# A change to a kernel

A Trainium2 kernel in raw Bass. Each change is traced through the code before it is run; then its result is given, and at the end why.

## The inputs

From the reference program:

~~~python
D_MODEL = 1024
BATCH = 1
SEQ = 256
DEPTH = 2
CTX_LEN = 256
GRID_W = 64
EPS = 1e-6
BR_WIDTH = D_MODEL // 2
N_BRANCH = 3
DA_SUB = 64
DA_VDIM = 2 * DA_SUB
DA_HEADS = BR_WIDTH // DA_VDIM
DA_QK = DA_HEADS * 2 * DA_SUB
BLOCK_Q = 128
ROPE_BASE = 10000.0
ROPE_NF = DA_SUB // 4
HY_WIDTH = BR_WIDTH
HY_SHORT = 3
HY_BANDS = 16
HY_EMB = 1 + 2 * HY_BANDS
HY_HIDDEN = 64
HY_TARGET = 1e-2
HY_FAST_DECAY = 0.3
HY_SLOW_DECAY = 1.5
HY_MIN_DECAY = math.log(HY_TARGET) / HY_SLOW_DECAY
HY_MAX_DECAY = math.log(HY_TARGET) / HY_FAST_DECAY
GM_WIDTH = BR_WIDTH
GM_GROUPS = 8
GM_CHUNK = 128
COL_K = 0
COL_V = COL_K + DA_QK
COL_Q = COL_V + BR_WIDTH
COL_GA = COL_Q + DA_QK
COL_HY = COL_GA + BR_WIDTH
COL_GB = COL_HY + 3 * HY_WIDTH
COL_GM = COL_GB + BR_WIDTH
COL_GC = COL_GM + 2 * GM_WIDTH
COL_MG = COL_GC + BR_WIDTH
COL_END = COL_MG + N_BRANCH * D_MODEL
DEPTH_2 = 1
HEAD_DIM = 64
ROPE_DIM = HEAD_DIM // 4
ROPE_THETA = 500000.0
NORM_EPS = 1e-6
ATTN_SCALE = HEAD_DIM ** -0.5
def setup_inputs(seed=0):
    out = dict(first_inputs(seed))
    for name, value in second_inputs(seed + 1).items():
        if name != "x":
            out[name + "_2"] = value
    return out
def setup_inputs(seed=0):
    import zlib
    import numpy as np
    out = dict(_drawn_inputs(seed))
    spreads = {}
    factors = {'ada_b': 2.77,
     'da_lambda': 6.628,
     'da_subln': 5.5,
     'hy_short_b': 3.892,
     'gm_ln_g': 8.0,
     'gm_ln_b': 8.0,
     'gm_bs': 3.044,
     'nsa_q_gain_2': 6.534,
     'nsa_kc_gain_2': 8.0,
     'nsa_ks_gain_2': 8.0,
     'nsa_kw_gain_2': 8.0,
     'nsa_pe_k_2': 8.0,
     'nsa_pe_v_2': 3.997,
     'moba_q_gain_2': 6.482,
     'moba_k_gain_2': 7.4,
     'g_ple_2': 3.849}
    for name, (base, spread) in spreads.items():
        noise = np.random.default_rng([zlib.crc32(name.encode()), seed]).standard_normal(out[name].shape)
        drawn = base * np.exp(spread * noise) if base else spread * noise
        out[name] = __import__('jax').numpy.asarray(drawn.astype(out[name].dtype))
    for name, factor in factors.items():
        out[name] = (out[name] * factor).astype(out[name].dtype)
    return out
~~~

## The kernel

This version passes the check below. Parts that the changes do not touch are left out, as marked.

~~~python
import math
import numpy as np
import concourse.bass as bass
from concourse import mybir
F32 = mybir.dt.float32
F32R = mybir.dt.float32r
I32 = mybir.dt.int32
ACT = mybir.ActivationFunctionType
ALU = mybir.AluOpType
AXX = mybir.AxisListType.X
P = 128
D = 1024
KT = D // P
TOK = 256
ALL = 2 * TOK
BR = 512
BT = BR // P
HEADS = 4
DEPTH = 2
EPS = 1e-6
RAW = 4
SPLIT = 4
AHEAD = 2
AHEAD_HI = 3
PARTS = (0, 2, 6, 8)
FILL = [1] * 7 + [2], [1] * 8
LN_FILL = [[3, 3, 3, 3], [3, 3]]
EARLY_SEL = 10
KEPT_SEL = 6
CROSS_SUMS = (18, 20, 22, 24, 25, 27, 29, 31)
CROSS_SQ = ((0, 1, 2, 3, 4), (5,), (6, 7), ())
# ... lines 32 to 38 stand in the diff
ROPE = ((0, 3), (3, 6), (6, 8))
D_FF = 2816
FT = D_FF // P
NCMP = 15
NEG = -1e30
TWO_PI = 2.0 * math.pi
MAGIC = 1.5 * 2.0 ** 23
CONST_0 = [("cond", P, KT * 32)]
CONST_A = [("ident", P, P), ("mean_all", P, P), ("eps", P, 1), ("zero", P, 1), ("ones", P, 1), ("mean_col", P, 15 + P),
           ("ada_b0", P, 24), ("ada_b1", P, 24), ("norm_pre0", P, 8), ("norm_pre1", P, 8), ("norm_post0", P, 8), ("norm_post1", P, 8),
           ("subln0", P, 1), ("subln1", P, 1), ("lambda", P, 512)]
CONST_B = [("hy_z", 33, TOK)] + [(f"hy_{n}{l}", r, c) for l in range(DEPTH) for n, r, c in
           (("w1", 33, 64), ("b1", 64, 1), ("w2", 64, 64), ("b2", 64, 1), ("freq", 64, 2), ("sw", P, 48), ("bias", P, 4))] + \
          [("rope", P, ALL), ("perm1", P, P), ("inv_freq", P, 1), ("head_gain", P, 15), ("causal", P, P), ("cmp_add", P, 2 * NCMP),
           ("cmp_any", P, 2), ("cmp_own", 8 * NCMP, 8), ("perm2", P, P), ("head_win", P, 26 + P), ("block_mean", P, P), ("pe_k", P, 16), ("pe_v", P, 16),
           ("g_mix", P, 8), ("g_ffn", P, 8), ("g_ple", P, 8)]
FILTER_COLS = TOK + 64 + 1 + 64 + 1 + 2
QUAD = [(0, 0), (0, 1), (1, 0), (1, 1), (0, 2), (1, 2), (2, 0), (2, 1), (2, 2), (0, 3), (1, 3), (2, 3), (3, 0), (3, 1), (3, 2), (3, 3)] + \
       [(i, k) for k in range(4, KT) for i in (0, 1)] + [(i, k) for i in (2, 3) for k in range(4, KT)]
def pi_parts():
    parts, rest = [], TWO_PI
    for _ in range(3):
        scale = 2.0 ** (8 - math.ceil(math.log2(rest)))
        part = math.floor(rest * scale) / scale
        parts.append(part)
        rest -= part
    return parts + [float(np.float32(rest))]
class Tally:
# ... lines 67 to 184 left out
class Kernel:
# ... lines 186 to 189 left out
    def __init__(self, nc, ins, out):
# ... lines 191 to 197 left out
        M, G = self.M, self.G
# ... lines 199 to 203 left out
    def mark(self, sem, *key):
        self.count[sem] = self.count.get(sem, 0) + 1
        if self.dry:
            assert key not in self.table, key
            self.table[key] = (sem, self.count[sem])
            return None, 1
        assert self.table[key] == (sem, self.count[sem]), key
        return self.sems[sem], 1
    def at(self, *key):
        if self.dry:
            return None, 0
        sem, value = self.table[key]
        return self.sems[sem], value
# ... lines 217 to 222 left out
    def landed(self, name):
        if self.dry:
            return None, 0
        return self.sems["in_" + name], self.table[name]
# ... lines 227 to 233 left out
    def raw_landed(self, t):
        if t < FRONT:
            return self.landed(f"ada{t}")
# ... lines 237 to 246 left out
    def memory(self):
        nc, sb = self.nc, self.sb
        self.G = [nc.alloc_psum_tensor(f"gemm_bank{i}", [P, 512], F32) for i in range(4)]
        self.M = [nc.alloc_psum_tensor(f"misc_bank{i}", [P, 512], F32) for i in range(4)]
# ... lines 251 to 254 left out
        at = nc.sbuf_base
# ... lines 256 to 258 left out
        at = nc.sbuf_base
        self.arena = sb("arena", [P, 24, ALL])
        self.arena_r = nc.alloc_sbuf_tensor_at("arena_r", [P, 24, ALL], F32R, offset=at)
        at = nc.sbuf_base
        self.y = sb("y", [P, 12, ALL])
        self.y_r = nc.alloc_sbuf_tensor_at("y_r", [P, 12, ALL], F32R, offset=at)
        self.tmp = sb("tmp", [P, 5, ALL])
        self.shared = sb("shared", [P, 2048])
        self.stat = sb("stat", [P, 40])
        self.sq_sum = sb("sq_sum", [P, ALL])
# ... lines 269 to 283 left out
        self.const_a = sb("const_a", [P, sum(c for _, _, c in CONST_A)])
        self.const_b = sb("const_b", [P, sum(c for _, _, c in CONST_B)])
        self.c = {}
        for whole, parts in ((self.const_0, CONST_0), (self.const_a, CONST_A), (self.const_b, CONST_B)):
# ... lines 288 to 333 left out
        self.cmp_stat = self.sq_sum[:, 0:32].rearrange("p (s h) -> p s h", s=2)
        self.pair_stat = [self.stat[:, 18 * e:18 * e + 18] for e in range(2)]
# ... lines 336 to 354 left out
    def pe_feature_joined(self, T, bank, hi, lo, begun=None):
        s = 1 if T.kind in ("ffg", "ffu") else 0
        for k in range(KT):
# ... lines 358 to 360 left out
            self.pe.matmul(bank[:, :], hi[:, c], self.hi_lo(k, s), start=(k == 0), stop=False)
            m = self.pe.matmul(bank[:, 0:TOK], lo[:, c], self.hi(k, s), start=False, stop=(k == KT - 1))
# ... lines 363 to 388 left out
    def pe_feature(self, T, bank, hi, lo, begun=None, col=0):
        if T.kind == "wout":
            h_hi, h_lo = ([half[:, k, 0:T.n] for k in range(KT)] for half in (self.mh, self.ml))
        elif T.l:
            h_hi, h_lo = ([half(k, 0) for k in range(KT)] for half in (self.hi, self.lo))
        else:
            h_hi, h_lo = ([half[:, k, 0:T.n] for k in range(KT)] for half in (self.hhi, self.hlo))
        for i in range(KT):
# ... lines 397 to 401 left out
            m = self.three(bank[:, 0:T.n], hi[:, c], lo[:, c], h_hi[k], h_lo[k], i == 0, i == KT - 1)
        return m
    def pe_tiles(self, n):
        for _ in range(n):
            self.pe_tile(self.tiles[self.pe_next])
            self.pe_next += 1
    def pe_tile(self, T):
# ... lines 409 to 416 left out
        if kind == "ada":
# ... lines 418 to 420 left out
            raw, bank = self.raw_tile(T.t), self.ada_bank(T)
# ... lines 422 to 426 left out
            for kk in range(2):
                c = 32 * ((2 * q + kk) % 4)
                m = pe.matmul(bank[c:c + 32, :], self.cond_w[:, 2 * q + kk, :], raw[:, kk * BR:(kk + 1) * BR], start=(q < 2), stop=(q >= 2), tile_position=(0, c))
# ... lines 430 to 508 left out
        if (l, g) in ASIDE:
            b = self.M[3]
            if (l, g) == ASIDE[1]:
                pe.wait_ge(*self.at("turned", *ASIDE[0]))
        else:
            b = self.pe_bank(self.extra["ada", l, g])
        pe.wait_ge(*self.at("rows", l, g))
        for i in range(4):
            m = pe.transpose(b[:, i * P:(i + 1) * P], rows[:, i * P:(i + 1) * P], self.ident)
        m.then_inc(*self.mark("pe_turn", "ada_turn", l, g))
    def ada_bank(self, T):
        return self.M[2] if (T.l, T.j[0]) in ASIDE else self.G[T.use % 4]
    def pe_ff_gate(self, T):
        if T.use >= 4:
            self.pe.wait_ge(*self.at("evac", T.use - 4))
        if T.j == 2:
            self.pe.wait_ge(*self.at("rstd", "g_ffn"))
        return self.M[T.use % 4]
    def pe_sum(self, stage, k, n, first=None, last=None):
        if stage in POOLED:
            if k == KT - 1:
                self.pe_pooled(stage, n)
            return
        first, last = k == 0 if first is None else first, k == KT - 1 if last is None else last
        self.pe.wait_ge(*self.at("sq", stage, k))
        self.pe.matmul(self.sum_bank.get(stage, self.M[0])[:, 0:n], self.c["mean_all"], self.tmp[:, k % 2, 0:n], start=first, stop=last).then_inc(*self.mark("pe_sum", "summed", stage, k))
    def pe_pooled(self, stage, n):
        bank = self.sum_bank.get(stage, self.M[0])[:, 0:n]
        self.pe.wait_ge(*self.at("pooled", stage, KT - 2))
# ... lines 538 to 553 stand in the diff
        pe, c = self.pe, self.c
        hid = self.hid(l)
        if s:
            pe.wait_ge(*self.at("hid", l, 0))
        pe.matmul(self.M[1][0:64, 0:TOK], c[f"hy_w{s + 1}{l}"], hid if s else c["hy_z"], start=True, stop=True).then_inc(*self.mark("pe_filter", "hid_mm", l, s))
    def pe_taps(self, l):
        pe, hid = self.pe, self.hid(l)
        pe.wait_ge(*self.at("hid", l, 1))
        pe.wait_ge(*self.landed(f"hy_w3{l}"))
        for part in range(2):
            for t in range(2):
                if l == 0 and part and t:
                    pe.wait_ge(*self.at("root", "x0", 1))
                pe.matmul(self.tap_bank(l, 2 * part + t)[:, :], hid[:, t::2], self.hy_w3[:, part * BR:(part + 1) * BR], start=True, stop=True).then_inc(*self.mark("pe_filter", "taps_mm", l, 2 * part + t))
    def tap_bank(self, l, i):
        return self.M[i if l else (i + 1) % 4]
    def tap_rows(self, l):
        b = 16 if l else 0
        return self.arena[:, b:b + 4, :], self.arena[:, b + 4:b + 8, :], self.y[:, 0:4, :] if l else self.arena[:, 8:12, :]
    def pe_tap_norm(self, l):
        pe, sq = self.pe, self.tap_rows(l)[1][:, 0, :]
        pe.wait_ge(*self.at("tap_add", l))
        for i in range(BT):
            m = pe.matmul(self.M[l][:, i:i + 1], sq[:, i * P:(i + 1) * P], self.c["ones"], start=True, stop=True)
        m.then_inc(*self.mark("pe_filter", "tap_norm", l))
    def spec_bank(self, l, i):
        if l == 0:
            return self.M[i]
        return self.M[1 + i] if i < 3 else self.G[self.extra["spec", 1] % 4]
    def pe_spec(self, l):
        pe, sd = self.pe, self.tap_rows(l)[2]
        pe.wait_ge(*self.at("tap_root", l))
        pe.wait_ge(*self.at("tap_sd", l))
        pe.wait_ge(*self.landed("dft"))
        for part in range(2):
            for par in range(2):
                if l and part and par:
                    self.pe_bank(self.extra["spec", 1])
                pe.matmul(self.spec_bank(l, 2 * part + par)[:, :], self.dft[:, par, part * P:(part + 1) * P], sd[:, 2 * part + par, :], start=True, stop=True).then_inc(*self.mark("pe_filter", "spec_mm", l, 2 * part + par))
    def pe_front(self):
        pe = self.pe
# ... lines 595 to 604 stand in the diff
    def pe_quad(self):
        pe, n = self.pe, 0
        tiles = self.tiles[FRONT:FRONT + 4]
        for step, (i, k) in enumerate(QUAD):
            T = tiles[i]
            s, c = T.t % SPLIT, slice(k * P, (k + 1) * P)
            if k == 0:
                pe.wait_ge(*self.at("tile_lo", T.t))
                self.pe_bank(T.use)
            if k == n:
                pe.wait_ge(*self.at("h", T.l, k))
                n += 1
            m = self.three(self.G[T.use % 4][:, 0:T.n], self.whi[:, s, c], self.wlo[:, s, c], self.hhi[:, k, 0:T.n], self.hlo[:, k, 0:T.n], k == 0, k == KT - 1)
            if k == KT - 1:
                m.then_inc(*self.mark("tile_used", "used", T.t))
            if step in QUAD_ADA:
                self.pe_tiles(2)
            elif step == QUAD_HIDDEN:
                self.pe_hidden(0, 1)
            elif step in QUAD_TURN:
                self.pe_turn(*ASIDE[QUAD_TURN.index(step)])
        assert self.pe_next == FRONT
        self.pe_next += 4
    def rows(self, l, g):
        return self.front_rows if (l, g) in self.FRONT_GROUPS else self.late_rows
    def half(self, s):
        return slice(s * TOK, (s + 1) * TOK)
    def pe_cross_sum(self, s, k):
        self.pe.wait_ge(*self.at("sq", ("res", 0, s), k))
        self.pe.matmul(self.M[0][:, self.half(s)], self.c["mean_all"], self.tmp[:, k % 2, self.half(s)], start=(k == 0), stop=(k == KT - 1)).then_inc(*self.mark("pe_sum", "summed", ("res", 0, s), k))
# ... lines 635 to 659 left out
    def pe_cross_step(self, T, k, side):
        w, s = slice(k * P, (k + 1) * P), T.t % SPLIT
        return self.three(self.G[T.use % 4][:, self.half(side)], self.whi[:, s, w], self.wlo[:, s, w], self.hi(k, side), self.lo(k, side), k == 0, k == KT - 1)
# ... lines 663 to 670 left out
    def pe_first(self):
# ... lines 672 to 678 left out
        self.pe.wait_ge(*self.landed("const_b"))
# ... lines 680 to 766 left out
    def pe_conv(self, l):
# ... lines 768 to 771 left out
        pe.wait_ge(*self.landed("idft"))
# ... lines 773 to 797 left out
    def pe_gmlp(self, l):
        pe, ntt = self.pe, 2 if l else 4
        vt = self.arena[:, 20:24, :]
        for t in range(ntt):
# ... lines 802 to 805 left out
            if t == 0:
                pe.wait_ge(*self.landed(f"gm_ws{l}"))
                pe.wait_ge(*self.at("conv_y", l, 0 if l else 1, BT - 1))
            for j in range(BT):
                for g in range(2):
                    half = slice(g * 64, g * 64 + 64)
                    m = pe.matmul(self.M[t][half, j * P:(j + 1) * P], vt[:, t, j * P + g * 64:j * P + g * 64 + 64], self.gm_ws[:, 2 * j + g, :], start=True, stop=True, tile_position=(0, g * 64))
            m.then_inc(*self.mark("pe_gmlp", "mix", l, t))
    def pe_block1(self, l):
# ... lines 815 to 831 left out
        for o in range(KT):
# ... lines 833 to 837 left out
            if o:
                self.pe_sum(("out", l), o - 1, n)
# ... lines 840 to 845 left out
        self.pe_sum(("out", l), KT - 1, n)
# ... lines 847 to 852 left out
        for k in range(KT):
            self.pe_sum(("res", l), k, n)
# ... lines 855 to 922 left out
    def pe_pair_values(self, p):
        i, j = divmod(p, 4)
        pe, mm, bank, n = self.pe, self.pe.matmul, self.pair_banks[p % 2][0], i + 1
# ... lines 926 to 929 left out
        for ab, o in enumerate(halves):
            h = 2 * j + ab
            mm(bank[o, 0:P], self.vc_blocks[:, h // 4, h % 4, :], self.PTc[:, i, :], start=True, stop=False)
        for kind in range(2):
            for kt in range(n):
                for ab, o in enumerate(halves):
                    b, c = self.region(p, ab, kind)
                    mm(bank[o, 0:P], self.VS[:, kt, kind * P + ab * 64:kind * P + ab * 64 + 64], self.PT[:, b, c + kt * P:c + (kt + 1) * P], start=False, stop=(kind == 1 and kt == i))
        for kt in range(n):
            for ab, o in enumerate(halves):
                (b, c), hd = self.region(p, ab, 2), (2 * j + ab) * 64
                m = mm(bank[o, P:2 * P], self.VM[:, kt, hd:hd + 64], self.PT[:, b, c + kt * P:c + (kt + 1) * P], start=(kt == 0), stop=(kt == i))
        m.then_inc(*self.mark("pe_att2", "pv2", p))
    def pe_block2(self):
        pe, mm = self.pe, self.pe.matmul
        b = self.M[1]
        pe.wait_ge(*self.landed("head_spread"))
        pe.wait_ge(*self.landed("ck_w2"))
        pe.wait_ge(*self.landed("cv_w2"))
# ... lines 949 to 1007 left out
        for o in range(KT):
            self.pe_tiles(1)
            if o:
                self.pe_sum("g_ffn", o - 1, TOK)
        self.pe_tiles(1)
        self.pe_sum("g_ffn", KT - 1, TOK)
        self.pe_tiles(2 * FT - 1 + FT)
        self.pe_tiles(1)
        for i in range(3):
            self.pe_sum("g_ple", i, TOK)
        self.pe_tiles(1)
        for i in range(3, 7):
            self.pe_sum("g_ple", i, TOK)
# ... lines 1021 to 1023 left out
        self.pe_sum("g_ple", 7, TOK)
# ... lines 1025 to 1040 left out
    def act_sq(self, stage, k, n, src):
        if k >= 2:
            self.act.wait_ge(*(self.at("pooled", stage, max(1, k - 2)) if stage in POOLED else self.at("summed", stage, k - 2)))
        return self.act.activation(self.tmp[:, k % 2, 0:n], src, ACT.Square)
    def act_root(self, stage, n):
        self.act.wait_ge(*self.at("summed", stage, KT - 1))
        self.act.activation(self.tmp[:, 2, 0:n], self.sum_bank.get(stage, self.M[0])[:, 0:n], ACT.Sqrt, bias=self.c["eps"]).then_inc(*self.mark("act_root", "root", stage))
# ... lines 1048 to 1061 left out
    def act_tile(self, T):
# ... lines 1063 to 1099 left out
        elif kind == "hy":
            act.wait_ge(*self.at("used", T.t))
            act.activation(self.arena[:, j, 0:n], b[:, 0:n], ACT.Identity, bias=self.sw[l][:, j, 3:4], scale=self.sw[l][:, j, 1:2]).then_inc(*self.mark("act_hy", "hy_mid", l, j))
# ... lines 1103 to 1125 left out
        elif kind == "wout":
            act.wait_ge(*self.at("used", T.t))
            act.wait_ge(*self.at("mod_gate", l))
            for s in range(n // TOK):
                t = slice(s * TOK, (s + 1) * TOK)
                act.activation(self.branch_out(j, s), b[:, t], ACT.Identity, bias=self.c["zero"], scale=self.mods[l][:, 16 + j, s:s + 1])
            self.act_sq(("out", l), j, n, b[:, 0:n]).then_inc(*self.mark("act_evac", "evac", T.use))
            self.also("sq", ("out", l), j)
        elif kind == "head":
# ... lines 1135 to 1137 left out
            act.activation(self.Z[:, self.SLOTS[j], :], b[:, 0:TOK], ACT.Identity, bias=self.c["zero"], scale=self.c["head_gain"][:, j:j + 1]).then_inc(*self.mark("act_head", "head_z", j))
# ... lines 1139 to 1152 left out
        elif kind == "wout2":
            if j >= 2:
                act.wait_ge(*self.at("pooled", "g_ffn", max(1, j - 2)))
            act.wait_ge(*self.at("evac", T.use))
            act.activation(self.tmp[:, j % 2, 0:TOK], self.x[:, j, 0:TOK], ACT.Square).then_inc(*self.mark("act_sq", "sq", "g_ffn", j))
# ... lines 1158 to 1167 left out
        elif kind == "ffu":
            th = self.tmp[:, T.use % 2, TOK:ALL]
            act.wait_ge(*self.at("used", T.t))
            act.activation(self.tmp[:, 3 + T.use % 2, TOK:ALL], b[:, TOK:ALL], ACT.Copy).then_inc(*self.mark("act_ffn", "ffu_low", j))
            act.wait_ge(*self.at("ffn_mul", j))
            act.activation(self.ah[:, j, :], th, ACT.Copy, scale=0.5).then_inc(*self.mark("act_ffn", "ffn_hi", j))
        elif kind == "pgate":
            act.wait_ge(*self.at("evac", T.use))
            act.activation(self.y[:, j, 0:TOK], self.y[:, j, 0:TOK], ACT.Tanh, scale=0.5).then_inc(*self.mark("act_ple", "ple_tanh", j))
    def act_merged(self, l, k, n):
        self.act.activation(self.mh[:, k, 0:n], self.y[:, k, 0:n], ACT.Copy, scale=0.5).then_inc(*self.mark("act_half", "merged_hi", l, k))
    def kept(self, k):
        return self.arena[:, k if k < KT else k + 8, TOK:ALL]
    def act_hidden(self, l, s):
        self.act.wait_ge(*self.at("hid_arg", l, s))
        self.act.activation(self.hid(l), self.tmp[0:64, 3, TOK:ALL], ACT.Sin).then_inc(*self.mark("act_filter", "hid", l, s))
    def act_tap_sq(self, l):
        act, (taps, sq, _) = self.act, self.tap_rows(l)
        act.wait_ge(*self.at("taps", l))
        for n in range(4):
            act.activation(sq[:, n, :], taps[:, n, :], ACT.Square).then_inc(*self.mark("act_filter", "tap_sq", l, n))
    def act_tap_root(self, l):
        self.act.wait_ge(*self.at("tap_norm", l))
        self.act.activation(self.hy_rs[:], self.M[l][:, 0:BT], ACT.Sqrt, bias=self.c["zero"]).then_inc(*self.mark("act_filter", "tap_root", l))
    def act_kern(self, l, part):
        self.act.wait_ge(*self.at("spec_mm", l, 2 * part + 1))
        self.act.activation(self.odd[:, part, :], self.spec_bank(l, 2 * part + 1)[:, :], ACT.Copy).then_inc(*self.mark("act_filter", "kern_odd", l, part))
        if l and part == 1:
# ... lines 1196 to 1215 stand in the diff
    def act_first(self):
        self.act_tiles(1, split=False)
        self.act_tiles(3)
        self.act_tap_sq(0)
        self.act_tiles(2)
        self.act_tap_root(0)
        self.act_tiles(1)
        for part in range(2):
            self.act_kern(0, part)
        self.act_tiles(1)
        self.act.wait_ge(*self.landed("const_b"))
    def act_exps(self, l, u):
        nkeys, c = self.units(l)[u][0][2], 10 * (u % 2)
        self.act.wait_ge(*self.at("maxima", l, u))
        for m in range(2):
            self.act.activation(self.tmp[:, m, 0:nkeys], self.M[m][:, 0:nkeys], ACT.Exp, bias=self.stat[:, c + 2 + m:c + 3 + m], scale=0.125, accum_out=self.stat[:, c + 4 + m:c + 5 + m]).then_inc(*self.mark("act_exp", "exp", l, u, m))
    def act_attention(self, l):
        act, units = self.act, self.units(l)
        n = len(units)
        self.act_exps(l, 0)
        self.act_tiles(1)
        for u in range(n):
            (q_off, k_off, nkeys), h, i = units[u]
            nkt = nkeys // P
            if l:
                self.act_tiles(FILL[0][u])
            elif u % 2 == 0:
                self.act_hi()
# ... lines 1244 to 1261 left out
        act.activation(self.tmp[:, 2, 0:P], self.M[0][:, 0:P], ACT.Sqrt, bias=self.c["eps"]).then_inc(*self.mark("act_att", "head_root", l))
    def act_conv(self, l):
# ... lines 1264 to 1266 left out
            act.wait_ge(*self.at("u_turned", l, i))
            act.activation(self.arena[:, 12 + i, :], self.M[i][:, :], ACT.Copy).then_inc(*self.mark("act_conv", "ut", l, i))
        self.act_tiles(1)
        for c in range(BT):
            act.activation(self.y[:, 4 + c, 0:seqs * TOK], self.arena[:, 4 + c, 0:seqs * TOK], ACT.Identity, bias=self.c["zero"], scale=self.c[f"hy_bias{l}"][:, c:c + 1]).then_inc(*self.mark("act_conv", "biased", l, c))
        for s in range(seqs):
            for part in range(2):
                act.wait_ge(*self.at("fwd", l, s, part, 1))
                if s:
                    act.wait_ge(*self.at("split", l, s - 1, part))
                act.activation(self.odd[:, part, :], self.M[2 * part + 1][:, :], ACT.Copy).then_inc(*self.mark("act_conv", "odd", l, s, part))
            self.act_tiles(4 if l else 2)
            if s + 1 < seqs:
                self.act_tiles(1)
    def ln_moments(self, ntt):
        return self.stat[:, 20:20 + 2 * ntt].rearrange("p (t v) -> p t v", v=2), self.stat[:, 28:28 + ntt]
    def act_gmlp(self, l):
        act, ntt = self.act, 2 if l else 4
        moments, roots = self.ln_moments(ntt)
        if l == 0:
            self.act_hi()
        act.wait_ge(*self.at("ln_var", l, ntt - 1))
        act.activation(roots, moments[:, :, 1], ACT.Sqrt, bias=self.c["eps"]).then_inc(*self.mark("act_gmlp", "ln_root", l))
        for t in range(ntt - 1):
            self.act_tiles(LN_FILL[l][t])
        if l == 0:
            self.act_tiles(1, split=False)
        self.act_tiles(LN_FILL[l][-1] - (l == 0))
    def act_h(self):
# ... lines 1296 to 1301 stand in the diff
                    self.act.activation(self.lam_e[l][:, 0:2], self.lam_e[l][:, 0:2], ACT.Exp).then_inc(*self.mark("act_mod", "lam_exp", l))
                self.act_tiles(4, split=False)
            if k % 2:
                self.act_h_sum(k)
            self.act.wait_ge(*self.at("h_sum", 0, k))
            t = self.tmp[:, (0, 1, 3, 4)[k % 4], :]
            self.act.activation(self.hhi[:, k, :], t, ACT.Copy).then_inc(*self.mark("act_half", "h_hi", 0, k))
            if k in (1, 2):
                self.act_hi()
    def act_h_sum(self, k):
        act, t = self.act, self.tmp[:, (0, 1, 3, 4)[k % 4], :]
        act.wait_ge(*self.at("normed", k))
        act.wait_ge(*self.at("mod" if k >= KT // 2 else "mod_begun", 0))
        if k >= 4:
            act.wait_ge(*self.at("h", 0, k - 4))
        for s in range(2):
            c = slice(s * TOK, (s + 1) * TOK)
            m = act.activation(t[:, c], self.arena[:, 12 + k, c], ACT.Identity, scale=self.modA[:, k, s:s + 1], bias=self.mods[0][:, k, s:s + 1])
        m.then_inc(*self.mark("act_h", "h_sum", 0, k))
    def act_hn(self, gain):
        for k in range(KT):
            self.act.wait_ge(*self.at("hn_sum", gain, k))
            self.act.activation(self.hi(k, 0), self.tmp[:, (0, 1, 3, 4)[k % 4], 0:TOK], ACT.Copy).then_inc(*self.mark("act_half", "hn_hi", gain, k))
    def act_cross_sq(self, s, k):
        self.act.wait_ge(*self.at("x_new", 0, s, k))
        if k >= 2:
            self.act.wait_ge(*self.at("summed", ("res", 0, s), k - 2))
        self.act.activation(self.tmp[:, k % 2, self.half(s)], self.x[:, k, self.half(s)], ACT.Square).then_inc(*self.mark("act_sq", "sq", ("res", 0, s), k))
    def act_cross_root(self, stage, s):
        self.act.activation(self.tmp[:, 2, self.half(s)], self.M[0][:, self.half(s)], ACT.Sqrt, bias=self.c["eps"]).then_inc(*self.mark("act_root", "root", stage, s))
    def act_cross_h(self, s):
        for k in range(KT):
            self.act.wait_ge(*self.at("h_sum", 1, s, k))
            self.act.activation(self.hi(k, s), self.tmp[:, (0, 1, 3, 4)[k % 4], self.half(s)], ACT.Identity, bias=self.mods[1][:, k, s:s + 1]).then_inc(*self.mark("act_half", "h_hi", 1, s, k))
    def act_cross(self):
        act = self.act
        act.wait_ge(*self.at("summed", ("out", 0), KT - 1))
        for s in range(2):
            self.act_cross_root(("out", 0), s)
# ... lines 1341 to 1346 left out
        act.wait_ge(*self.at("summed", ("res", 0, 0), KT - 1))
        self.act_cross_root(("res", 0), 0)
# ... lines 1349 to 1354 left out
        act.wait_ge(*self.at("summed", ("res", 0, 1), KT - 1))
        self.act_cross_root(("res", 0), 1)
        self.act_cross_h(1)
    def act_block1(self, l):
# ... lines 1359 to 1381 left out
        for o in range(KT):
            if o == 5 - 4 * l:
                act.activation(self.stat[:, 38:39], self.c["eps"], ACT.Sqrt, bias=self.c["zero"])
            self.act_tiles(3 if l == 0 and o in WOUT_ADA else 1)
            if l == 0 and o in (1, 3):
                self.act_hidden(1, o // 2)
# ... lines 1388 to 1393 left out
        for k in range(KT):
            act.wait_ge(*self.at("x_new", l, k))
            self.act_sq(("res", l), k, n, self.x[:, k, 0:n]).then_inc(*self.mark("act_sq", "sq", ("res", l), k))
# ... lines 1397 to 1419 left out
    def act_pair_exps(self, p):
        i, j = divmod(p, 4)
        act, st = self.act, self.pair_stat[p % 2]
        for ab in range(2):
            act.wait_ge(*self.at("maxima2", p, ab))
            for kind in range(3):
                c = 3 * ab + kind
                m = act.activation(self.E[:, ab, kind, 0:P * (i + 1)], self.score(p, ab, kind), ACT.Exp, bias=st[:, c:c + 1], scale=self.factor[:, i, j, ab, kind:kind + 1], accum_out=st[:, 6 + c:7 + c])
# ... lines 1428 to 1432 left out
    def act_block2(self):
# ... lines 1434 to 1456 left out
        act.activation(self.hr, self.M[0][0:32, 0:TOK], ACT.Sqrt, bias=self.c["eps"][0:32, :])
        act.activation(kc_r, b[:, 0:NCMP], ACT.Sqrt, bias=self.c["eps"]).then_inc(*self.mark("act_head", "hr_root"))
# ... lines 1459 to 1478 left out
        act.wait_ge(*self.landed("ple"))
        act.activation(self.ph, self.ple, ACT.Copy).then_inc(*self.mark("act_half", "ple_hi"))
        self.act_tiles(FT)
        for i, o in enumerate(self.DORDER):
            act.wait_ge(*self.at("dacc", o))
            act.activation(self.hi(o, 0), self.x[:, o, 0:TOK], ACT.Copy, scale=self.c["g_ple"][:, o:o + 1]).then_inc(*self.mark("act_half", "hn_hi", "g_ple", o))
            self.act_sq("g_ple", i, TOK, self.x[:, o, 0:TOK]).then_inc(*self.mark("act_sq", "sq", "g_ple", i))
# ... lines 1486 to 1489 left out
    def scalar_program(self):
# ... lines 1491 to 1494 left out
        act.dma_start(self.const_a[:], ins["const_a"]).then_inc(*self.landing("const_a"))
        act.wait_ge(*self.landed("const_0"))
# ... lines 1497 to 1506 left out
    def dve_rstd(self, stage, n):
        self.dve.wait_ge(*self.at("root", stage))
# ... lines 1509 to 1522 left out
    def dve_tile(self, T):
# ... lines 1524 to 1540 left out
        elif kind == "sel":
            br, pair, o = j
            th, acc = self.tmp[:, T.use % 2, 0:n], self.y[:, 2 * pair + o, 0:n]
            dve.wait_ge(*self.at("sel_tanh", T.use))
            if br == 0:
                dve.scalar_tensor_tensor(acc, th, 1.0, b[:, 0:n], ALU.add, ALU.mult).then_inc(*self.mark("dve_evac", "evac", T.use))
            else:
                self.own(dve.scalar_tensor_tensor(th, th, 1.0, b[:, 0:n], ALU.add, ALU.mult))
                dve.tensor_tensor(acc, acc, th, ALU.add).then_inc(*self.mark("dve_evac", "evac", T.use))
            if br == 2 and 2 * pair + o:
                self.dve_merged(l, 2 * pair + o - 1, n)
        elif kind == "term" and l and 4 * j[0] + j[1] < KEPT_SEL:
            dve.wait_ge(*self.at("used", T.t))
            for o in range(2):
                k = 2 * j[1] + o
                acc, th, term = self.y[:, k, 0:n], self.kept(KT * j[0] + k), self.G[(T.use + o) % 4][:, 0:n]
                if j[0] == 0:
                    dve.scalar_tensor_tensor(acc, th, 1.0, term, ALU.add, ALU.mult).then_inc(*self.mark("dve_evac", "evac", T.use + o))
                else:
                    self.own(dve.scalar_tensor_tensor(th, th, 1.0, term, ALU.add, ALU.mult))
                    dve.tensor_tensor(acc, acc, th, ALU.add).then_inc(*self.mark("dve_evac", "evac", T.use + o))
# ... lines 1562 to 1580 left out
                    dve.scalar_tensor_tensor(self.lo(k, 0), self.acc2[:, k, :], 0.5, self.hi(k, 0).bitcast(F32), ALU.mult, ALU.subtract).then_inc(*self.mark("dve_half", "merged", 2, k))
# ... lines 1582 to 1613 left out
        self.dve.scalar_tensor_tensor(self.ml[:, k, 0:n], self.y[:, k, 0:n], 0.5, self.mh[:, k, 0:n].bitcast(F32), ALU.mult, ALU.subtract).then_inc(*self.mark("dve_half", "merged", l, k))
# ... lines 1615 to 1622 left out
        self.dve.scalar_tensor_tensor(self.al[:, f, :], th, 0.5, self.ah[:, f, :].bitcast(F32), ALU.mult, ALU.subtract).then_inc(*self.mark("dve_half", "ffn_lo", f))
    def dve_half(self, gain, k, s):
        self.dve.wait_ge(*self.at("hn_hi", gain, k))
        self.dve.scalar_tensor_tensor(self.lo(k, s), self.x[:, k, 0:TOK], self.c[gain][:, k:k + 1], self.hi(k, s).bitcast(F32), ALU.mult, ALU.subtract).then_inc(*self.mark("dve_half", "hn", gain, k))
    def dve_turned(self, l, g):
        aside = (l, g) in ASIDE
        bank = self.M[3] if aside else self.G[self.extra["ada", l, g] % 4]
        self.dve.wait_ge(*self.at("ada_turn", l, g))
        strips = bank[:, :].rearrange("p (m q s) -> p m s q", m=4, q=4)[:, :, 0:2, :]
# ... lines 1632 to 1649 left out
    def dve_hidden(self, l, s):
        v, c = self.dve, self.c
        arg, k = self.tmp[0:64, 3, TOK:ALL], self.tmp[0:64, 4, 0:TOK]
        v.wait_ge(*self.at("hid_mm", l, s))
        self.own(v.tensor_scalar(arg, self.M[1][0:64, 0:TOK], c[f"hy_b{s + 1}{l}"], c[f"hy_freq{l}"][:, s:s + 1], ALU.add, ALU.mult))
        self.dve_sine(arg, k).then_inc(*self.mark("dve_filter", "hid_arg", l, s))
    def dve_taps(self, l):
        v, a = self.dve, self.tap_rows(l)[0]
        v.wait_ge(*self.landed(f"hy_decay{l}"))
        for i in (2, 0, 1, 3):
            v.wait_ge(*self.at("taps_mm", l, i))
            m = v.tensor_tensor(a[:, i, :], self.tap_bank(l, i)[:, :], self.decay[:, i % 2, :], ALU.mult)
            if i == 2:
                self.own(m)
                v.memset(a[0:1, 2, :], 0.0)
        m.then_inc(*self.mark("dve_filter", "taps", l))
    def dve_tap_add(self, l):
        v, sq = self.dve, self.tap_rows(l)[1]
        v.wait_ge(*self.at("tap_sq", l, 3))
        self.own(v.tensor_tensor(sq[:, 0:2, :], sq[:, 0:2, :], sq[:, 2:4, :], ALU.add))
        v.tensor_tensor(sq[:, 0, :], sq[:, 0, :], sq[:, 1, :], ALU.add).then_inc(*self.mark("dve_filter", "tap_add", l))
    def dve_tap_rs(self, l):
        self.dve.wait_ge(*self.at("tap_root", l))
        self.dve.reciprocal(self.hy_rs[:], self.hy_rs[:]).then_inc(*self.mark("dve_filter", "hy_rs", l))
    def dve_tap_sd(self, l):
        v, (a, _, sd) = self.dve, self.tap_rows(l)
        v.wait_ge(*self.at("taps", l))
        v.tensor_tensor(sd[:, 0:2, :], a[:, 0:2, :], a[:, 2:4, :], ALU.add)
        v.tensor_tensor(sd[:, 2:4, :], a[:, 0:2, :], a[:, 2:4, :], ALU.subtract).then_inc(*self.mark("dve_filter", "tap_sd", l))
    def dve_kern(self, l):
        v = self.dve
        for part, k in enumerate((self.kre, self.kim)):
            even, odd = self.spec_bank(l, 2 * part)[:, :], self.odd[:, part, :]
            v.wait_ge(*self.at("spec_mm", l, 2 * part))
            v.wait_ge(*self.at("kern_odd", l, part))
            v.tensor_tensor(k[:, 0, :], even, odd, ALU.add)
            if part:
                m = v.scalar_tensor_tensor(k[:, 1, :], even, -1.0, odd, ALU.mult, ALU.add)
# ... lines 1688 to 1709 stand in the diff
        v.wait_ge(*self.landed("ctx"))
        self.dve_normed(0, 2)
        self.dve_tiles(FRONT, split=False)
        self.dve_turned(0, 2)
        self.dve_mod_half(0)
        self.dve_next = FRONT
    def dve_lambdas(self):
        v = self.dve
        for l in range(DEPTH):
            v.wait_ge(*self.at("lam_exp", l))
            e = self.lam_e[l]
            self.own(v.tensor_tensor(e[:, 2:3], e[:, 1:2], e[:, 0:1], ALU.subtract))
            v.tensor_scalar(e[:, 3:4], e[:, 2:3], -(0.8 - 0.6 * math.exp(-0.3 * l)), None, ALU.add).then_inc(*self.mark("dve_mod", "lam", l))
    def dve_first(self):
        self.dve_tiles(2, split=False)
        self.dve_tiles(1)
        self.dve_taps(0)
        self.dve_tiles(1)
        self.dve_tap_sd(0)
        self.dve_tiles(1)
        self.dve_tap_add(0)
        self.dve_tap_rs(0)
        self.dve.wait_ge(*self.landed("const_b"))
    def dve_trig(self, i, part):
        v, arg, k = self.dve, self.tmp[:, 3, 0:TOK], self.tmp[:, 4, 0:TOK]
        if part == 0:
            v.wait_ge(*(self.at("trig", 0) if i else self.landed("pos")))
            self.own(v.tensor_copy(k, self.pos[:]))
# ... lines 1738 to 1749 left out
    def dve_maxima(self, l, u):
        v, nkeys, c, st = self.dve, self.units(l)[u][0][2], 10 * (u % 2), self.stat
# ... lines 1752 to 1755 left out
    def dve_attention(self, l):
        v, st, units = self.dve, self.stat, self.units(l)
# ... lines 1758 to 1856 left out
    def dve_gmlp(self, l):
        v, st, ntt, early = self.dve, self.stat, 2 if l else 4, 1 if l else 2
# ... lines 1859 to 1868 left out
        for name in ("ln_g", "ln_b", "gm_bs"):
            v.wait_ge(*self.landed(f"{name}{l}"))
# ... lines 1871 to 1900 left out
    def dve_mod_half(self, part):
        v, mod = self.dve, self.mods[0]
        half = slice(4 * part, 4 * part + 4)
        shift_scale = mod[:, 0:16, :].rearrange("p (a k) s -> p a k s", a=2)[:, :, half, :]
        bias = self.c["ada_b0"][:, 0:16].rearrange("p (a k) -> p a k", a=2)[:, :, half].unsqueeze(3).broadcast_to([P, 2, 4, 2])
        for g in (part, 2 + part):
            v.wait_ge(*(self.at("turned", 0, g) if (0, g) in ASIDE else self.at("evac", self.extra["ada", 0, g])))
        self.own(v.tensor_tensor(shift_scale, shift_scale, bias, ALU.add))
        gain = self.both("norm_pre0", 8)[:, half, :]
        v.scalar_tensor_tensor(self.modA[:, half, :], mod[:, 8 + 4 * part:12 + 4 * part, :], 1.0, gain, ALU.add, ALU.mult).then_inc(*self.mark("dve_mod", "mod" if part else "mod_begun", 0))
    def dve_mod_gate(self, l):
        v, mod, b = self.dve, self.mods[l], self.both(f"ada_b{l}", 24)
        v.wait_ge(*self.at("evac", self.extra["ada", l, 5]))
        self.own(v.tensor_tensor(mod[:, 16:24, :], mod[:, 16:24, :], b[:, 16:24, :], ALU.add))
        v.tensor_tensor(mod[:, 16:24, :], mod[:, 16:24, :], self.both(f"norm_post{l}", 8), ALU.mult).then_inc(*self.mark("dve_mod", "mod_gate", l))
    def dve_h_sum(self, k):
        v, mod, A, t = self.dve, self.mods[0], self.modA, self.tmp[:, (0, 1, 3, 4)[k % 4], :]
        v.wait_ge(*self.at("mod" if k >= KT // 2 else "mod_begun", 0))
        v.wait_ge(*self.at("normed", k))
        for s in range(2):
            c = slice(s * TOK, (s + 1) * TOK)
            m = v.tensor_scalar(t[:, c], self.arena[:, 12 + k, c], A[:, k, s:s + 1], mod[:, k, s:s + 1], ALU.mult, ALU.add)
        m.then_inc(*self.mark("dve_h", "h_sum", 0, k))
    def dve_h_lo(self, k):
        v = self.dve
        v.wait_ge(*self.at("h_hi", 0, k))
        v.tensor_tensor(self.hlo[:, k, :], self.tmp[:, (0, 1, 3, 4)[k % 4], :], self.hhi[:, k, :].bitcast(F32), ALU.subtract).then_inc(*self.mark("dve_half", "h", 0, k))
    def dve_h(self):
        v = self.dve
        self.dve_h_sum(0)
        self.dve_lo()
        self.dve_h_lo(0)
        self.dve_normed(2, 3)
        self.dve_h_sum(2)
        self.dve_h_lo(1)
        self.dve_lo()
        self.dve_normed(3, 4)
        self.dve_h_lo(2)
        self.dve_lo()
# ... lines 1940 to 1950 stand in the diff
        self.dve_h_lo(4)
        v.wait_ge(*self.at("hid", 0, 1))
        self.dve_h_sum(6)
        for k in range(5, KT):
            self.dve_h_lo(k)
        self.dve_lambdas()
    def dve_hn(self, gain):
        v, slots = self.dve, (0, 1, 3, 4)
        self.dve_rstd({"g_mix": ("res", 1)}.get(gain, gain), TOK)
        for k in range(KT + 1):
            if k < KT:
                t = self.tmp[:, slots[k % 4], 0:TOK]
                v.scalar_tensor_tensor(t, self.x[:, k, 0:TOK], self.c[gain][:, k:k + 1], self.tmp[:, 2, 0:TOK], ALU.mult, ALU.mult).then_inc(*self.mark("dve_h", "hn_sum", gain, k))
            if k:
                q = k - 1
                v.wait_ge(*self.at("hn_hi", gain, q))
                v.tensor_tensor(self.lo(q, 0), self.tmp[:, slots[q % 4], 0:TOK], self.hi(q, 0).bitcast(F32), ALU.subtract).then_inc(*self.mark("dve_half", "hn", gain, q))
    def dve_cross_rstd(self, stage, s):
        r = self.tmp[:, 2, self.half(s)]
        self.dve.wait_ge(*self.at("root", stage, s))
        self.dve.reciprocal(r, r).then_inc(*self.mark("dve_rstd", "rstd", stage, s))
        self.dve.wait_ge(*self.at("rstd", stage, s))
    def dve_cross_new(self, s, k):
        v, c = self.dve, self.half(s)
        out, x = self.branch_out(k, s), self.x[:, k, c]
        self.own(v.tensor_tensor(out, out, self.tmp[:, 2, c], ALU.mult))
        v.tensor_tensor(x, x, out, ALU.add).then_inc(*self.mark("dve_x", "x_new", 0, s, k))
    def dve_cross_h(self, s):
        v, c, mod = self.dve, self.half(s), self.mods[1]
# ... lines 1980 to 1985 left out
                v.scalar_tensor_tensor(self.lo(q, s), self.tmp[:, (0, 1, 3, 4)[q % 4], c], mod[:, q, s:s + 1], self.hi(q, s).bitcast(F32), ALU.add, ALU.subtract).then_inc(*self.mark("dve_half", "h", 1, s, q))
# ... lines 1987 to 2004 left out
    def dve_block1(self, l):
# ... lines 2006 to 2034 left out
        for o in range(KT):
            self.dve_tiles(3 if l == 0 and o in WOUT_ADA else 1)
            if l == 0 and o in (0, 2):
                self.dve_hidden(1, o // 2)
# ... lines 2039 to 2054 left out
    def dve_compress(self, which):
        v, pe_t = self.dve, self.c[f"pe_{which}"]
        v.wait_ge(*self.at("cmp_pair", which))
        for g in range(2):
            for half in range(2):
                jj = slice(8 * half, 8 * half + 8)
                blocks = self.cmp_pair[:, g, 8 * half:8 * half + 8 * NCMP].rearrange("p (n b) -> p b n", b=8)
# ... lines 2062 to 2120 left out
        self.dve.scalar_tensor_tensor(self.halves[:, j:j + 5:4, ALL + TOK:2 * ALL], self.Y[:, :, j, :], 1.0, self.halves[:, j:j + 5:4, ALL:ALL + TOK].bitcast(F32), ALU.mult, ALU.subtract).then_inc(*self.mark("dve_half", "att_lo", j))
# ... lines 2122 to 2209 left out
        v.scalar_tensor_tensor(self.pl, self.ple, 1.0, self.ph.bitcast(F32), ALU.mult, ALU.subtract).then_inc(*self.mark("dve_half", "ple_lo"))
# ... lines 2211 to 2240 left out
    def pool_sums(self, stage, n):
        pool, acc = self.pool, self.sq_sum[:, 0:n]
        pool.wait_ge(*self.at("sq", stage, 0))
        for k in range(1, KT - 1):
            pool.wait_ge(*self.at("sq", stage, k))
            if k > 1:
                pool.wait_ge(*self.at("pooled", stage, k - 1))
            pool.tensor_tensor(acc, self.tmp[:, 0, 0:n] if k == 1 else acc, self.tmp[:, k % 2, 0:n], ALU.add).then_inc(*self.mark("pool_sum", "pooled", stage, k))
# ... lines 2249 to 2276 left out
    def sync_program(self):
# ... lines 2278 to 2290 left out
        for g in range(3):
            sp.wait_ge(*self.landed(f"out{g}"))
# ... lines 2293 to 2318 left out
def _layout(i):
# ... lines 2320 to 2431 left out
    def rotation(half, width, rotated):
        m = np.zeros((P, P), f)
        for x in range(P):
            if x % 64 < rotated:
                if x % width < half:
                    m[x + half, x] = -1.0
                else:
                    m[x - half, x] = 1.0
# ... lines 2440 to 2463 left out
    for n in range(14):
        for half in range(2):
            sp[2 * n + half, n, half * 64:half * 64 + 64] = 1.0
    a["head_win"], a["head_spread"] = win, sp
    a["block_mean"] = np.kron(np.eye(2, dtype=f), np.full((64, 64), 1.0 / 64, f))
    a["mean_all"], a["eps"], a["zero"], a["ones"] = np.full((P, P), 1.0 / D, f), np.full((P, 1), EPS, f), np.zeros((P, 1), f), np.ones((P, 1), f)
    a["mean_col"] = np.zeros((P, 15 + P), f)
    a["mean_col"][:, 15] = 1.0 / P
    for whole, parts in (("const_0", CONST_0), ("const_a", CONST_A), ("const_b", CONST_B)):
        packed, at = np.zeros((P, sum(c for _, _, c in parts)), f), 0
# ... lines 2474 to 2489 left out
~~~

## The check

Each version is built for the chip and then run in the instruction-level simulator with its race detector on. The run must end, and the outputs must be finite and agree with the reference within bounds. A version can fail by a data race, a semaphore race, a deadlock, NaN or inf, wrong values, a read of memory that it has not written, or a refusal by the build. The simulator fills memory that was never written with NaN and refuses most reads of bytes that still belong to an earlier tile.

## Change 1, to the kernel above

~~~diff
--- before.py
+++ after.py
@@ -32,7 +32,7 @@
 CROSS_KEYS = ((0, 0), (1, 0), (2, 0), (0, 1), (1, 1), (3, 0), (2, 1), (3, 1))
 FRONT_ADA = (0, 2, 1, 3)
 ASIDE = ((0, 1), (0, 3))
-QUAD_ADA, QUAD_TURN, QUAD_HIDDEN = (2, 5, 8, 11), (7, 13), 4
+QUAD_ADA, QUAD_TURN, QUAD_HIDDEN = (1, 3, 6, 8), (5, 10), 9
 FRONT = 4 * len(FRONT_ADA)
 LANDINGS = 8
 WOUT_ADA = {0: (4, (0, 1)), 1: (4, (2, 3)), 3: (5, (0, 1)), 4: (5, (2, 3))}
@@ -538,16 +538,14 @@
         self.pe.matmul(bank, self.c["mean_all"], self.sq_sum[:, 0:n], start=True, stop=False)
         self.pe.wait_ge(*self.at("sq", stage, KT - 1))
         self.pe.matmul(bank, self.c["mean_all"], self.tmp[:, (KT - 1) % 2, 0:n], start=False, stop=True).then_inc(*self.mark("pe_sum", "summed", stage, KT - 1))
-    def pe_first_sum(self, k):
-        self.pe.wait_ge(*self.at("sq", "x0", 0, k))
-        self.pe.matmul(self.M[0][:, self.half(0)], self.c["mean_all"], self.tmp[:, k % 2, self.half(0)], start=(k == 0), stop=(k == KT - 1)).then_inc(*self.mark("pe_sum", "summed", "x0", 0, k))
-    def pe_first_pooled(self):
-        pe, bank = self.pe, self.M[0][:, self.half(1)]
-        pe.wait_ge(*self.at("root", "x0", 0))
-        pe.wait_ge(*self.at("pooled", "x0", KT - 2))
-        pe.matmul(bank, self.c["mean_all"], self.sq_sum[:, self.half(1)], start=True, stop=False)
-        pe.wait_ge(*self.at("sq", "x0", 1, KT - 1))
-        pe.matmul(bank, self.c["mean_all"], self.tmp[:, (KT - 1) % 2, self.half(1)], start=False, stop=True).then_inc(*self.mark("pe_sum", "summed", "x0", 1, KT - 1))
+    def pe_first_pooled(self, s):
+        pe, bank = self.pe, self.M[0][:, self.half(s)]
+        if s:
+            pe.wait_ge(*self.at("root", "x0", 0))
+        pe.wait_ge(*self.at("pooled", "x0", s, KT - 2))
+        pe.matmul(bank, self.c["mean_all"], self.sq_sum[:, self.half(s)], start=True, stop=False)
+        pe.wait_ge(*self.at("sq", "x0", s, KT - 1))
+        pe.matmul(bank, self.c["mean_all"], self.tmp[:, (KT - 1) % 2, self.half(s)], start=False, stop=True).then_inc(*self.mark("pe_sum", "summed", "x0", s, KT - 1))
     def hid(self, l):
         return self.tmp[0:64, 3, 0:TOK] if l else self.y[0:64, 0, 0:TOK]
     def pe_hidden(self, l, s):
@@ -595,10 +593,10 @@
         pe.wait_ge(*self.landed("const_h"))
         self.pe_hidden(0, 0)
         pe.wait_ge(*self.landed("const_a"))
-        for k in range(KT):
-            self.pe_first_sum(k)
-        self.pe_tiles(5)
-        self.pe_first_pooled()
+        self.pe_tiles(2)
+        self.pe_first_pooled(0)
+        self.pe_tiles(3)
+        self.pe_first_pooled(1)
         self.pe_turn(0, 0)
         self.pe_tiles(3)
         self.pe_turn(0, 2)
@@ -1196,20 +1194,22 @@
             self.also("evac", self.extra["spec", 1])
     def act_front(self):
         act = self.act
-        act.wait_ge(*self.landed("const_a"))
-        act.activation(self.stat[:, 38:39], self.c["eps"], ACT.Sqrt, bias=self.c["zero"])
         act.wait_ge(*self.at("cond_silu"))
         for s in range(2):
             act.wait_ge(*self.landed(("x", "ctx")[s]))
             for k in range(KT):
                 if k >= 2:
-                    act.wait_ge(*(self.at("pooled", "x0", max(1, k - 2)) if s else self.at("summed", "x0", 0, k - 2)))
+                    act.wait_ge(*self.at("pooled", "x0", s, max(1, k - 2)))
                 act.activation(self.tmp[:, k % 2, self.half(s)], self.x[:, k, self.half(s)], ACT.Square).then_inc(*self.mark("act_sq", "sq", "x0", s, k))
-            if s:
+            if s == 0:
+                act.wait_ge(*self.landed("const_a"))
+                act.activation(self.stat[:, 38:39], self.c["eps"], ACT.Sqrt, bias=self.c["zero"])
+            else:
+                act.wait_ge(*self.at("summed", "x0", 0, KT - 1))
+                self.act_cross_root("x0", 0)
                 self.act_tiles(4, split=False)
-            act.wait_ge(*self.at("summed", "x0", s, KT - 1))
-            self.act_cross_root("x0", s)
-        self.act_hidden(0, 0)
+                act.wait_ge(*self.at("summed", "x0", 1, KT - 1))
+                self.act_cross_root("x0", 1)
         self.act_tiles(4, split=False)
         for _ in range(AHEAD + FRONT):
             self.act_hi()
@@ -1296,6 +1296,7 @@
         for k in range(KT):
             if k == KT // 2:
                 self.act_tiles(4, split=False)
+                self.act_hidden(0, 0)
                 self.act_hidden(0, 1)
                 for l in range(DEPTH):
                     self.act.wait_ge(*self.at("lam_sum", l))
@@ -1688,22 +1689,22 @@
             else:
                 m = v.tensor_tensor(k[:, 1, :], even, odd, ALU.subtract)
             m.then_inc(*self.mark("dve_filter", "kern", l, part))
-    def dve_sums(self):
-        v, acc = self.dve, self.sq_sum[:, self.half(1)]
-        v.wait_ge(*self.at("sq", "x0", 1, 0))
+    def dve_sums(self, s):
+        v, acc = self.dve, self.sq_sum[:, self.half(s)]
+        v.wait_ge(*self.at("sq", "x0", s, 0))
         for k in range(1, KT - 1):
-            v.wait_ge(*self.at("sq", "x0", 1, k))
+            v.wait_ge(*self.at("sq", "x0", s, k))
             if k > 1:
-                v.wait_ge(*self.at("pooled", "x0", k - 1))
-            v.tensor_tensor(acc, self.tmp[:, 0, self.half(1)] if k == 1 else acc, self.tmp[:, k % 2, self.half(1)], ALU.add).then_inc(*self.mark("dve_sum", "pooled", "x0", k))
+                v.wait_ge(*self.at("pooled", "x0", s, k - 1))
+            v.tensor_tensor(acc, self.tmp[:, 0, self.half(s)] if k == 1 else acc, self.tmp[:, k % 2, self.half(s)], ALU.add).then_inc(*self.mark("dve_sum", "pooled", "x0", s, k))
     def dve_normed(self, a, b):
         for k in range(a, b):
             self.dve.tensor_tensor(self.arena[:, 12 + k, :], self.x[:, k, :], self.tmp[:, 2, :], ALU.mult).then_inc(*self.mark("dve_x", "normed", k))
     def dve_front(self):
         v = self.dve
-        self.dve_hidden(0, 0)
+        self.dve_sums(0)
+        self.dve_sums(1)
         self.dve_cross_rstd("x0", 0)
-        self.dve_sums()
         self.dve_cross_rstd("x0", 1)
         self.dve_turned(0, 0)
         v.wait_ge(*self.landed("x"))
@@ -1940,11 +1941,13 @@
         self.dve_h_lo(3)
         self.dve_lo()
         self.dve_normed(4, 8)
-        self.dve_hidden(0, 1)
+        v.wait_ge(*self.at("h", 0, 3))
+        self.dve_hidden(0, 0)
         v.wait_ge(*self.landed("const_a"))
         for l in range(DEPTH):
             self.dve_lambda(l)
         self.dve_turned(0, 1)
+        self.dve_hidden(0, 1)
         self.dve_turned(0, 3)
         self.dve_mod_half(1)
         self.dve_h_sum(4)
~~~

### Trace

1. Hunks in order.
- Constants: `QUAD_ADA` (2,5,8,11)→(1,3,6,8), `QUAD_TURN` (7,13)→(5,10), `QUAD_HIDDEN` 4→9. These order PE work on M[1], M[2], M[3].
- `pe_first_sum` is removed. `pe_first_pooled(s)` now serves both halves: bank M[0], operands `sq_sum` and `tmp[:,1]`, semaphore `pe_sum`.
- `pe_front`: two ada tiles, pooled(0), three tiles, pooled(1).
- `act_front`: the `const_a` wait and Sqrt preload move after the x squares. Root 0 moves after the ctx squares. `act_hidden(0, 0)` leaves.
- `act_h`: `act_hidden(0, 0)` enters at k=4, before `act_hidden(0, 1)`.
- `dve_sums(s)`: keys gain `s`. `dve_front` runs sums 0, sums 1, rstd 0, rstd 1 and loses `dve_hidden(0, 0)`.
- `dve_h`: `dve_hidden(0, 0)` sits behind a wait on h(0,3), and `dve_hidden(0, 1)` moves after `dve_turned(0, 1)`.

2. Tile counts. `pe_front` issues 2+3+3 = 8 tiles, as 5+3 before. The quad issues 4·2 = 8, so `assert self.pe_next == FRONT` sees 16. `FRONT_ADA` is (0,2,1,3), so steps 1 and 3 finish group 1 and steps 6 and 8 finish group 3. Turn (0,1) at step 5 and turn (0,3) at step 10 each follow their four tiles.

3. Do the squares overwrite unread data? ACT k=2 and k=3 wait pooled 1, which read `tmp[:,0]` and `tmp[:,1]`. k=4 rewrites slot 0, last read by pooled 2, and waits `max(1, 2)`. k=7 rewrites slot 1, last read by pooled 5, and waits 5. The DVE covers k=0..6; PE adds k=7 from slot (KT-1)%2 = 1 after `sq, x0, s, 7`. All eight terms are present, each once. The halves occupy different columns of `tmp` and `sq_sum`, so s=1, k=0 and 1 need no wait. The accumulator dependency on one engine is closed by the wait on `pooled, x0, s, k-1`.

4. M[0]. Pooled(0) writes columns 0:256 with `start=True` and then accumulates. ACT root 0 reads them after `summed, x0, 0, 7`. Pooled(1) would clear the bank's written bits and could collide with that read; `if s: pe.wait_ge(*self.at("root", "x0", 0))` orders it after. Half 0's sum has already been read by then. The PSUM page of the Trainium skill says `first_mm` clears bits over the whole bank, not data, so the group for half 1 is clean.

5. Does the front cycle? ACT finishes the x squares (needing DVE sums 0), then `const_a`, the ctx squares (needing DVE sums 1), then summed 0, root 0, four tiles, summed 1, root 1. The DVE does both sums before waiting root 0. PE needs two ada tiles before pooled(0), then three more, then root 0, which awaits nothing past pooled(0). ACT's four tiles are PE tiles 0..3, issued before pooled(1). PE tile 4 belongs to the next group. No printed edge goes backwards. Some waits inside the ada branch of `pe_tile` are left out.

6. `eps` and `mean_all`: ACT waits `const_a` before the preload and both roots; PE waits it before pooled(0). The squares use no named constant. `dve_normed` still waits `landed("x")` and `landed("ctx")`.

7. Does the early `pe_hidden(0, 0)` result survive in M[1] until `dve_h`? In between PE writes M[0], G banks (ada groups 0 and 2, the quad), M[2] (`ada_bank` for ASIDE) and M[3] (turns). None is M[1]. The next M[1] write is `pe_hidden(0, 1)`, which waits hid(0,0); that ACT write waits `hid_arg` (0,0), later than the DVE read. The filter constants reach the DVE through `hid_mm`, which follows PE's `const_h` wait.

8. `dve_hidden(0, 0)` writes `tmp[0:64, 3, TOK:ALL]` and `tmp[0:64, 4, 0:TOK]`. Slots for h are (0,1,3,4)[k%4], so k=2 uses slot 3 and k=3 slot 4. ACT's reads of both precede `h_hi` 2 and 3, which `dve_h_lo` waits; the DVE's own reads are closed by `v.wait_ge(*self.at("h", 0, 3))`. The next writers are DVE `dve_h_sum(6)`, behind hid(0,1), and ACT `act_h_sum(7)`, behind both hidden calls in ACT order and thus behind `hid_arg` (0,1), later than the last use of slot 4 as scratch.

9. `dve_hidden(0, 1)` rewrites the argument that ACT reads for hid(0,0). The DVE waits `hid_mm` (0,1); PE issued that after waiting hid(0,0), the completion of ACT's read. Ordered transitively. ACT then writes hid(0,1) over `y[0:64, 0, 0:TOK]`, which PE's second matmul reads; `hid_arg` (0,1) comes after `hid_mm` (0,1). `pe_taps` still waits hid(0,1).

10. Deadlock in the quad, the sharpest question. The steps run (0,0),(0,1),(1,0),(1,1),(0,2),(1,2),(2,0),(2,1),(2,2),(0,3),(1,3).
- PE step 5 turns (0,1) and needs rows(0,1). The writer is in a left-out part; taken as the `act_tiles(4)` at k=4, it needs h_hi 0..3, from DVE sums 0 and 2 and ACT sums 1 and 3, none of which needs a PE step past group 1.
- ACT then waits `hid_arg` (0,0): the DVE reaches it after `dve_h_lo(3)` and `dve_normed(4, 8)`, with no PE quad result.
- The DVE goes on to the lambdas and `dve_turned(0, 1)`, waiting step 5, which holds no DVE item after hid_arg(0,0).
- PE steps 6 and 8 issue group 3 into M[2], free once group 1 is evacuated. Step 9 waits h(0,3), then hid(0,0), then issues `hid_mm` (0,1).
- The DVE, past turned(0,1), makes `hid_arg` (0,1). ACT makes hid(0,1), passes `lam_sum` (made before turned(0,1)), and takes the second four tiles. Rows(0,3) feed step 10, whose M[3] wait on turned(0,1) is already met.
- `dve_turned(0, 3)` and `dve_mod_half(1)` then release `dve_h_sum(4)`; no QUAD step through 15 has k≥4.
The chain is acyclic. Here step 5 precedes step 9, in the order in which the DVE waits for them.

11. Tile halves: PE waits `tile_lo` for quad tile 2 at step 6 and tile 3 at step 12. The four `dve_lo` calls all precede `dve_hidden(0, 0)`, so neither delays the chain.

12. Keys: `pooled, x0, s, k` is marked and awaited with the same four parts; `summed, x0, 0, 7` and `summed, x0, 1, 7` still exist. Printed lines hold no awaiter of the removed `summed, x0, 0, k<7`. Each of `dve_sum`, `dve_filter`, `act_filter` and `pe_sum` is counted in one engine's order, so moved marks stay monotone.

13. Weighing. No fault found. The riskiest access is `dve_hidden(0, 1)` overwriting the shared argument while ACT may read it for hid(0,0), closed by `pe.wait_ge(*self.at("hid", l, 0))` before `hid_mm` (0,1). What stays open is the unseen ada waits and the aliases of `sq_sum` half 0 early on. The forecast is a pass.

Verdict before the run: it passes the check (chance of passing: 87 in 100).

### Result

The version passed the check. It also gave the right result on a Trainium2 chip.

## Why change 1 passed

A near version failed with a data race:

~~~text
RaceCondition: Single-core race (core 0)
WRITE(tmp) without proper synchronization with prior op READ(tmp) which is DVE instruction #33, but this WRITE is only synchronized with DVE instructions through #32.
Prior Instruction I-11638 : DVE TensorTensor wait:S[act_half]>=3 out=[dt.float32r@halves_set+2560:[[8192, 128], [1, 512]]] in=[dt.float32@tmp_set+1536:[[2560, 128], [1, 512]], dt.float32@halves_set+2048:[[8192, 128], [1, 512]]] op=AluOpType.subtract  update:S[dve_half]++1
[cut]
~~~

From that version to this one:

~~~diff
--- before.py
+++ after.py
@@ -1942,4 +1942,5 @@
         self.dve_lo()
         self.dve_normed(4, 8)
+        v.wait_ge(*self.at("h", 0, 3))
         self.dve_hidden(0, 0)
         v.wait_ge(*self.landed("const_a"))
~~~

The tightest place is the scratch of `dve_hidden(0, 0)` in its new position: it writes `tmp[0:64, 3, TOK:ALL]`, and `dve_h_lo(2)` reads slot 3 whole. `v.wait_ge(*self.at("h", 0, 3))` orders the two: h(0,3) is marked on `dve_half` after h(0,2), so both lo subtractions are done.

The near version lacks only that line. Its message names a DVE subtract reading `tmp_set+1536`; 1536 / 512 = 3, the slot of k=2, after `S[act_half]>=3`, so that is `dve_h_lo(2)`. The writer is cut off; likely it is the first `tensor_scalar` of `dve_hidden(0, 0)`. Its wait on `hid_mm` (0,0) gives no cover, since PE issues that matmul in `pe_front`, before any h.

Before the change `dve_hidden(0, 1)` stood there. With `QUAD_HIDDEN` 4, PE had waited h(0,2) at step (0,2) before issuing `hid_mm` (0,1), so the DVE's wait on it covered slot 3.

The message supplies the rule: a DVE write must be synchronized past an earlier DVE read of the same bytes; position in the queue is not enough for the checker. The skill's VectorE page measures read-after-write on one engine, not this order; no run of the near version on a chip is shown.

The trace in hindsight. Step 8 decided it: it gave slot 3 to k=2 and slot 4 to k=3 and closed the DVE's own reads with `v.wait_ge(*self.at("h", 0, 3))`. Step 13 ranked the overwrite of the shared argument in step 9 as riskiest; the near run shows step 8's line to be load-bearing. Step 10 guessed the writer of rows(0,1) and placed `lam_sum` from left-out lines; steps 5 and 7 lean on unprinted waits and tile code. The pass settles those doubts about deadlock for this program.

To carry over. When a DVE step using scratch is moved, or the matmul it waits on is issued earlier, check whether the old wait also ordered the scratch write behind earlier DVE reads of that slot; if so, find the wait that now does.
